# A change to a kernel

A Trainium2 kernel in Tile for eight cores. Each change is traced through the code before it is run; then its result is given, and at the end why.

## The inputs

From the reference program:

~~~python
D_MODEL = 1024
BATCH = 1
SEQ = 1024
DEPTH = 1
GLA_HEADS = 4
GLA_DK = D_MODEL // 2
GLA_DV = D_MODEL
GLA_HK = GLA_DK // GLA_HEADS
GLA_HV = GLA_DV // GLA_HEADS
GLA_RANK = 16
GLA_TAU = 16.0
GLA_CHUNK = 64
SB_HEADS = 8
SB_WIDTH = D_MODEL
SB_HD = SB_WIDTH // SB_HEADS
SB_BLOCK = 128
N_BRANCH = 2
EPS = 1e-6
SPLIT_SIZES = [GLA_DK, GLA_DK, GLA_DV, GLA_DV, GLA_RANK,
               SB_WIDTH, SB_WIDTH, SB_WIDTH, SB_WIDTH, N_BRANCH * D_MODEL]
SPLIT_IDX = [int(v) for v in np.cumsum(SPLIT_SIZES)[:-1]]
IN_COLS = int(sum(SPLIT_SIZES))
kernel_name = "gla_stickbreaking_gated_hybrid"
_drawn_inputs = setup_float32
def setup_float32(seed: int = 0) -> dict:
    key = jax.random.key(0)
    ks = jax.random.split(key, 12)
    f = jnp.float32
    x = jax.random.normal(ks[0], (BATCH, SEQ, D_MODEL), f)
    norm_g = 1.0 + 0.02 * jax.random.normal(ks[1], (D_MODEL,), f)
    w_in = jax.random.normal(ks[2], (D_MODEL, IN_COLS), f) * D_MODEL ** -0.5
    w_dec_up = jax.random.normal(ks[3], (GLA_RANK, GLA_DK), f) * GLA_RANK ** -0.5
    b_dec = 0.1 * jax.random.normal(ks[4], (GLA_DK,), f)
    gla_norm_g = 1.0 + 0.02 * jax.random.normal(ks[5], (GLA_HV,), f)
    w_pa = jax.random.normal(ks[6], (GLA_DV, D_MODEL), f) * GLA_DV ** -0.5
    w_pb = jax.random.normal(ks[7], (SB_WIDTH, D_MODEL), f) * SB_WIDTH ** -0.5
    b_gate = 0.01 * jax.random.normal(ks[8], (N_BRANCH * D_MODEL,), f)
    w_o = jax.random.normal(ks[9], (D_MODEL, D_MODEL), f) * D_MODEL ** -0.5
    final_g = 1.0 + 0.02 * jax.random.normal(ks[10], (D_MODEL,), f)
    return {"x": x, "norm_g": norm_g, "w_in": w_in, "w_dec_up": w_dec_up, "b_dec": b_dec,
            "gla_norm_g": gla_norm_g, "w_pa": w_pa, "w_pb": w_pb, "b_gate": b_gate,
            "w_o": w_o, "final_g": final_g}
def setup_float32(seed=0):
    import zlib
    import numpy as np
    out = dict(_drawn_inputs(seed))
    spreads = {}
    factors = {'norm_g': 3.724, 'b_dec': 4.247, 'gla_norm_g': 23.771, 'b_gate': 27.805, 'final_g': 8.518}
    for name, (base, spread) in spreads.items():
        noise = np.random.default_rng([zlib.crc32(name.encode()), seed]).standard_normal(out[name].shape)
        drawn = base * np.exp(spread * noise) if base else spread * noise
        out[name] = __import__('jax').numpy.asarray(drawn.astype(out[name].dtype))
    for name, factor in factors.items():
        out[name] = (out[name] * factor).astype(out[name].dtype)
    return out
def setup_inputs():
    return {k: jnp.asarray(v).astype(jnp.bfloat16) for k, v in setup_float32(0).items()}
~~~

## The kernel

This version passes the check below. Lines that stand in the diff are not repeated here, as marked.

~~~python
import contextlib
import math
import numpy as np
import concourse.bass as bass
import concourse.tile as tile
from concourse import mybir
from concourse.libnrt import PhysicalAddress, get_dma_mask_from_physical, logical_to_physical_core_id
AF = mybir.ActivationFunctionType
ALU = mybir.AluOpType
BF = mybir.dt.bfloat16
F32 = mybir.dt.float32
EPS = 1e-6
GROUPS = [list(range(8))]
def input_shard_spec():
    return {}
def rev(ap):
    dims = [list(d) for d in ap.ap]
    step, n = dims[-1]
    dims[-1] = [-step, n]
    return bass.AP(ap.tensor, ap.offset + step * (n - 1), dims)
def engines_for(src, dsts, n):
    used = {}
    load = [0] * 16
    order = sorted(dsts, key=lambda d: bin(get_dma_mask_from_physical(src, d)).count("1"))
    for d in order:
        legal = [e for e in range(16) if get_dma_mask_from_physical(src, d) >> e & 1]
        pick = sorted(legal, key=lambda e: (load[e], e))[:n]
        for e in pick:
            load[e] += 1
        used[d] = sum(1 << e for e in pick)
    return used
def kernel(tc, ins, outs):
    nc = tc.nc
    x, w_in = ins["x"], ins["w_in"]
    out = outs[0]
    x2d = x[0]
    pid = nc.partition_id()
    hid = nc.s_assert_within(pid >> 1, 0, 3, skip_runtime_bounds_check_because="partition id is below 8")
    par = pid & 1
    OFF_GQ, OFF_GV, OFF_GG, OFF_RK = 0, 1024, 2048, 3072
    OFF_SQ, OFF_SK, OFF_SV, OFF_SG, OFF_M = 3088, 4112, 5136, 6160, 7184
    SC = 128.0 ** -0.5
    def wcols(start, n):
        return w_in[:, bass.ds(start, n)].rearrange("(k p) c -> p k c", p=128)
    with (
        tc.sbuf_pool(name="const", bufs=1) as cp,
        tc.sbuf_pool(name="work", bufs=2) as wk,
        tc.psum_pool(name="ps", bufs=1) as ps,
        contextlib.ExitStack() as es,
    ):
        nc.scalar.preload_act_table_set("natural_log_exp_and_others")
        xall = cp.tile([128, 8, 1024], BF, name="xall", tag="big")
        wsq = cp.tile([128, 8, 128], BF, name="wsq", tag="wsq")
        wsk = cp.tile([128, 8, 128], BF, name="wsk", tag="wsk")
        wsg = cp.tile([128, 8, 128], BF, name="wsg", tag="wsg")
        wgx = cp.tile([128, 8, 128], BF, name="wgx", tag="wgx")
        wgg = cp.tile([128, 8, 128], BF, name="wgg", tag="wgg")
        wn = cp.tile([128, 8, 256], BF, name="wn")
        wrk = cp.tile([128, 8, 16], BF, name="wrk")
        wma = cp.tile([128, 8, 1024], BF, name="wma", tag="wma")
        wmb = cp.tile([128, 8, 1024], BF, name="wmb")
        wpa = cp.tile([128, 8, 1024], BF, name="wpa")
        wpb = cp.tile([128, 8, 1024], BF, name="wpb")
        gn = cp.tile([128, 8], BF, name="gn")
        gng = cp.tile([128, 1], BF, name="gng")
        bdec = cp.tile([128, 1], BF, name="bdec")
        bgate = cp.tile([128, 16], BF, name="bgate")
# ... lines 68 to 95 stand in the diff
        zmask = cp.tile([128, 128], BF, name="zmask")
        ones = cp.tile([128, 128], BF, name="ones")
        neghalf = cp.tile([128, 8], F32, name="neghalf")
        epsb = cp.tile([128, 1], F32, name="epsb")
        scmask = cp.tile([128, 16, 64], BF, name="scmask")
        nc.gpsimd.memset(ones[:], 1.0)
        nc.gpsimd.memset(epsb[:], EPS)
        nc.gpsimd.memset(ident[:], 0.0)
        nc.gpsimd.affine_select(out=ident[:], in_=ident[:], compare_op=ALU.not_equal, fill=1.0,
                                base=0, pattern=[[-1, 128]], channel_multiplier=1)
        nc.gpsimd.memset(zmask[:], 0.0)
        nc.gpsimd.affine_select(out=zmask[:], in_=zmask[:], compare_op=ALU.is_gt, fill=-30000.0,
                                base=0, pattern=[[-1, 128]], channel_multiplier=1)
        nc.gpsimd.memset(scmask[:], 1.0)
        nc.gpsimd.memset(scmask[:, :, 0:1], 0.0)
        nc.gpsimd.memset(cmask[:], 1.0)
        nc.gpsimd.affine_select(out=cmask[:], in_=cmask[:], compare_op=ALU.is_ge, fill=0.0,
# ... lines 113 to 157 stand in the diff
        nc.scalar.activation(out=rcol[:], in_=pss[:, 0:8], func=AF.Ln, scale=1.0 / 1024, bias=epsb[:])
        nc.scalar.activation(out=rcol[:], in_=rcol[:], func=AF.Exp, scale=-0.5)
# ... lines 160 to 232 stand in the diff
                base = arm.logical - rank
                items = items_of(rank)
                phys = [logical_to_physical_core_id(base + d, arm.node_id_4, trn_type="TRN2") for d, _, _ in items]
                masks = engines_for(int(arm) % 128, phys, n)
                trs = []
                for (d, o, i), ph in zip(items, phys):
                    pa = PhysicalAddress.from_phys(ph, node_id=arm.node_id_4)
                    trs.append(bass.RemoteDMATransfer(
                        dma_engine_mask=masks[ph], src=bass.Src(i),
                        dst=bass.Dst(o, rid=pa.rid, pnc=pa.pnc, write_sem=sem.sem)))
# ... lines 243 to 272 stand in the diff
                if c1 == L:
                    nc.tensor.matmul(z[:, L - 128 - c0:L - c0], lhsT=qT[:, il], rhs=kT[:, L - 128:L], start=True, stop=False)
# ... lines 275 to 292 stand in the diff
        kt = cp.tile([128, 8, 2, 64], BF, name="kt")
        q2 = cp.tile([128, 8, 2, 64], BF, name="q2")
        kd = cp.tile([128, 8, 2, 64], BF, name="kd")
        qe, ke = gx2[:, 0, :], gx2[:, 1, :]
        ke4 = ke.rearrange("p (a c b) -> p a c b", c=2, b=64)
        qe4 = qe.rearrange("p (a c b) -> p a c b", c=2, b=64)
        def gla_prep(h):
            a = slice(h * 4, h * 4 + 4)
            nc.gpsimd.tensor_tensor(out=kt[:, a, 0, :], in0=ke4[:, a, 0, :], in1=Pe[:, a, :].to_broadcast([128, 4, 64]), op=ALU.mult)
            nc.gpsimd.tensor_copy(kt[:, a, 1, :], ke4[:, a, 1, :])
            nc.gpsimd.tensor_tensor(out=kd[:, a], in0=kt[:, a], in1=Po[:, a, :].unsqueeze(2).to_broadcast([128, 4, 2, 64]), op=ALU.mult)
            nc.gpsimd.tensor_tensor(out=q2[:, a, 1, :], in0=qe4[:, a, 1, :], in1=Pe[:, a, :].to_broadcast([128, 4, 64]), op=ALU.mult)
            nc.gpsimd.tensor_copy(q2[:, a, 0, :], qe4[:, a, 0, :])
        ktf = kt[:].rearrange("p a c b -> p (a c b)")
        kdf = kd[:].rearrange("p a c b -> p (a c b)")
# ... lines 308 to 327 stand in the diff
            if b < 7:
                nc.tensor.matmul(pg[:, 256:384], lhsT=ktn[:], rhs=vg, start=True, stop=True)
                Sn = wk.tile([128, 128], F32, name="S")
                if S is None:
                    nc.vector.tensor_copy(Sn[:], pg[:, 256:384])
                else:
                    nc.vector.scalar_tensor_tensor(out=Sn[:], in0=S[:], scalar=PeP[:, b, :], in1=pg[:, 256:384],
                                                   op0=ALU.mult, op1=ALU.add)
                Sbn = wk.tile([128, 128], BF, name="Sb")
                nc.scalar.activation(out=Sbn[:], in_=Sn[:], func=AF.Copy)
                state[:] = [Sn, Sbn]
            osq = wk.tile([128, 128], BF, name="osq")
# ... lines 340 to 351 stand in the diff
            for c in range(4):
                blk = q * 4 + c
                for k in range(8):
                    wmx = wma if q < 2 else wmb
                    nc.tensor.matmul(p[:, c * 128:(c + 1) * 128], lhsT=wmx[:, k, (blk & 7) * 128:((blk & 7) + 1) * 128],
                                     rhs=hown[:, k, :], start=(k == 0), stop=(k == 7))
            for c in range(4):
# ... lines 359 to 409 stand in the diff
            nc.tensor.matmul(prn[:, h4 * 128:(h4 + 1) * 128], lhsT=rnb[:, h4, :], rhs=identf[:], start=True, stop=True)
        oa = cp.tile([128, 4, 2, 128], BF, name="oa", tag="wsq")
        prn3 = prn[:].rearrange("p (h t) -> p h t", h=4)
        rg4 = rgla[:].rearrange("p (h c) f -> p h c f", c=2)
        for c in range(2):
            nc.vector.tensor_tensor(out=oa[:, :, c, :], in0=rg4[:, :, c, 0:128], in1=prn3, op=ALU.mult)
        oa8 = oa[:].rearrange("p h c t -> p (h c) t")
        ya = cp.tile([128, 8, 128], BF, name="ya", tag="wsk")
        for q in range(2):
            p = mm_ps()
            for c in range(4):
                blk = q * 4 + c
                for k in range(8):
                    nc.tensor.matmul(p[:, c * 128:(c + 1) * 128], lhsT=wpa[:, k, blk * 128:(blk + 1) * 128],
                                     rhs=oa8[:, k, :], start=(k == 0), stop=(k == 7))
            nc.vector.tensor_tensor(out=ya[:, q * 4:q * 4 + 4, :], in0=p[:].rearrange("p (a t) -> p a t", a=4),
                                    in1=gates[:, q * 4:q * 4 + 4, :], op=ALU.mult)
        mT = cp.tile([128, 8, 128], BF, name="mT", tag="wgx")
        for q in range(2):
            p = mm_ps()
            for c in range(4):
                blk = q * 4 + c
# ... lines 432 to 438 stand in the diff
        x2 = cp.tile([128, 1024], F32, name="x2", tag="sp")
        fs = cp.tile([128, 2], F32, name="fs")
        sqj = cp.tile([128, 1024], BF, name="sqj", tag="wgg")
        for g in range(2):
            sl = slice(g * 512, (g + 1) * 512)
            p = mm_ps()
            for k in range(8):
                nc.tensor.matmul(p[:], lhsT=mT[:, k, :], rhs=wo[:, k, sl], start=(k == 0), stop=(k == 7))
            nc.vector.tensor_tensor(out=x2[:, sl], in0=p[:], in1=xown[:, sl], op=ALU.add)
            nc.scalar.activation(out=sqj[:, sl], in_=x2[:, sl], func=AF.Square, accum_out=fs[:, g:g + 1])
        fsum = cp.tile([128, 1], F32, name="fsum")
        nc.vector.tensor_tensor(out=fsum[:], in0=fs[:, 0:1], in1=fs[:, 1:2], op=ALU.add)
        nc.vector.tensor_scalar(out=fsum[:], in0=fsum[:], scalar1=1.0 / 1024, scalar2=EPS, op0=ALU.mult, op1=ALU.add)
        frs = cp.tile([128, 1], F32, name="frs")
        nc.gpsimd.tensor_tensor(out=frs[:], in0=fsum[:], in1=neghalf[:, 0:1], op=ALU.pow)
        yo = cp.tile([128, 1024], BF, name="yo", tag="wsg")
        nc.vector.scalar_tensor_tensor(out=yo[:], in0=x2[:], scalar=frs[:], in1=fg[:], op0=ALU.mult, op1=ALU.mult)
        send(s_y, lambda r: [(0, yall[:, r, :], yo[:])], 8)
        with tc.If(pid == 0):
            cc.wait_inc(s_y, 64, acquire=[yall[:]])
            o3 = out[0].rearrange("(r p) f -> p r f", p=128)
            for h in range(4):
                nc.sync.dma_start(out=o3[:, h * 2:h * 2 + 2, :], in_=yall[:, h * 2:h * 2 + 2, :])
~~~

## The check

Each version is built for the chip and then run in the instruction-level simulator with its race detector on. The run must end, and the outputs must be finite and agree with the reference within bounds. A version can fail by a data race, a semaphore race, a deadlock, NaN or inf, wrong values, a read of memory that it has not written, or a refusal by the build. The simulator fills memory that was never written with NaN and refuses most reads of bytes that still belong to an earlier tile. Tile gives a tile its slot at its first write; tiles of one tag take their slots in the order in which the code first writes them, while other ready work may be reordered; a deadlock over slots is found when the kernel is built. The race detector takes semaphore waits and drains, with what follows from them, as order. Queue order serves between TensorE's matmuls and transposes, except in the row-tile case below; on another engine it does not order a compute instruction's write after an earlier compute instruction's read, whatever the distance. It also counts as data races, when nothing orders them, two engines on one PSUM bank and 32-partition quadrant, reads included; two matmuls from different row tiles of one tiling mode into one bank and quadrant; and two Pool instructions in which different Q7 cores both read or both write the same 16 partitions, the cores being counted from each operand's start partition. A wait on an engine's compute instruction covers its earlier compute instructions. Most reads of SBUF or PSUM bytes last written under another tensor's name are refused, padding included.

## Change 1, to the kernel above

~~~diff
--- before.py
+++ after.py
@@ -68,28 +68,43 @@
         fg = cp.tile([128, 1024], BF, name="fg")
         wdec = cp.tile([16, 128], BF, name="wdec")
         xown = cp.tile([128, 1024], BF, name="xown")
+        def ld(out_, in_):
+            nc.sync.dma_start(out=out_, in_=in_)
+        def xt_load(k):
+            nc.sync.dma_start_transpose(out=xall[:, k, :], in_=x2d[:, k * 128:(k + 1) * 128])
+        def whalf(w, off, h):
+            nc.scalar.dma_start(out=w[:, h * 4:h * 4 + 4, :], in_=w_in[h * 512:h * 512 + 512, bass.ds(pid * 128 + off, 128)]
+                                .rearrange("(k p) c -> p k c", p=128))
+        table = np.zeros((2, 128, 2), np.float32)
+        table[0, :, 0], table[0, :, 1] = -1.0 / 16, math.log(SC)
+        table[1, :, 0], table[1, :, 1] = 1.0 / 16, 0.0
+        esl = cp.tile([128, 2], F32, name="esl")
+        whalf(wsq, OFF_SQ, 0)
+        xt_load(0)
         nc.scalar.dma_start(out=gn[:], in_=ins["norm_g"][:].rearrange("(k p) -> p k", p=128))
-        nc.sync.dma_start_transpose(out=xall[:, 0, :], in_=x2d[:, 0:128])
-        nc.scalar.dma_start(out=wsq[:], in_=wcols(pid * 128 + OFF_SQ, 128))
-        nc.scalar.dma_start(out=wsk[:], in_=wcols(pid * 128 + OFF_SK, 128))
-        for k in range(1, 8):
-            nc.sync.dma_start_transpose(out=xall[:, k, :], in_=x2d[:, k * 128:(k + 1) * 128])
-        nc.sync.dma_start(out=wrk[:], in_=wcols(OFF_RK, 16))
-        nc.sync.dma_start(out=wn[:, :, 0:128], in_=wcols(pid * 128 + OFF_SV, 128))
-        nc.sync.dma_start(out=wn[:, :, 128:256], in_=wcols(pid * 128 + OFF_GV, 128))
-        nc.sync.dma_start(out=wdec[:], in_=ins["w_dec_up"][:, bass.ds(hid * 128, 128)])
-        nc.sync.dma_start(out=bdec[:], in_=ins["b_dec"][bass.ds(hid * 128, 128)].unsqueeze(1))
-        nc.sync.dma_start(out=wgx[:], in_=wcols(hid * 128 + par * 512 + OFF_GQ, 128))
-        nc.sync.dma_start(out=wgg[:], in_=wcols(pid * 128 + OFF_GG, 128))
-        nc.sync.dma_start(out=wsg[:], in_=wcols(pid * 128 + OFF_SG, 128))
-        nc.sync.dma_start(out=gng[:], in_=ins["gla_norm_g"][bass.ds(par * 128, 128)].unsqueeze(1))
-        nc.sync.dma_start(out=bgate[:], in_=ins["b_gate"][:].rearrange("(b p) -> p b", p=128))
-        nc.sync.dma_start(out=xown[:], in_=x2d[bass.ds(pid * 128, 128), :])
-        nc.sync.dma_start(out=wma[:], in_=wcols(OFF_M, 1024))
-        nc.sync.dma_start(out=wmb[:], in_=wcols(OFF_M + 1024, 1024))
-        nc.sync.dma_start(out=wpa[:], in_=ins["w_pa"][:].rearrange("(k p) c -> p k c", p=128))
-        nc.sync.dma_start(out=wpb[:], in_=ins["w_pb"][:].rearrange("(k p) c -> p k c", p=128))
-        nc.sync.dma_start(out=fg[:], in_=ins["final_g"][:].partition_broadcast(128))
+        whalf(wsk, OFF_SK, 0)
+        xt_load(1)
+        xt_load(2)
+        whalf(wsq, OFF_SQ, 1)
+        xt_load(3)
+        whalf(wsk, OFF_SK, 1)
+        for k in range(4, 8):
+            xt_load(k)
+        ld(wrk[:], wcols(OFF_RK, 16))
+        ld(wdec[:], ins["w_dec_up"][:, bass.ds(hid * 128, 128)])
+        ld(bdec[:], ins["b_dec"][bass.ds(hid * 128, 128)].unsqueeze(1))
+        ld(wn[:, :, 0:128], wcols(pid * 128 + OFF_SV, 128))
+        ld(wn[:, :, 128:256], wcols(pid * 128 + OFF_GV, 128))
+        ld(esl[:], nc.inline_tensor(table, name="esltab")[bass.ds(par, 1)].rearrange("a p c -> (a p) c"))
+        ld(wgx[:], wcols(hid * 128 + par * 512 + OFF_GQ, 128))
+        ld(wsg[:], wcols(pid * 128 + OFF_SG, 128))
+        ld(wgg[:], wcols(pid * 128 + OFF_GG, 128))
+        ld(gng[:], ins["gla_norm_g"][bass.ds(par * 128, 128)].unsqueeze(1))
+        ld(bgate[:], ins["b_gate"][:].rearrange("(b p) -> p b", p=128))
+        def big(dst, src2d, h):
+            ld(dst[:, h * 2:h * 2 + 2, :], src2d[h * 256:h * 256 + 256, :].rearrange("(k p) c -> p k c", p=128))
+        wm_a, wm_b = w_in[:, OFF_M:OFF_M + 1024], w_in[:, OFF_M + 1024:OFF_M + 2048]
+        big(wma, wm_a, 0)
         ident = cp.tile([128, 128], BF, name="ident")
         identf = cp.tile([128, 128], F32, name="identf")
         cmask = cp.tile([128, 128], F32, name="cmask")
@@ -113,45 +128,62 @@
                                 base=0, pattern=[[1, 128]], channel_multiplier=-1)
         nc.gpsimd.memset(neghalf[:], -0.5)
         nc.gpsimd.tensor_copy(identf[:], ident[:])
-        table = np.zeros((2, 128, 2), np.float32)
-        table[0, :, 0], table[0, :, 1] = -1.0 / 16, math.log(SC)
-        table[1, :, 0], table[1, :, 1] = 1.0 / 16, 0.0
-        esl = cp.tile([128, 2], F32, name="esl")
-        nc.scalar.dma_start(out=esl[:], in_=nc.inline_tensor(table, name="esltab")[bass.ds(par, 1)].rearrange("a p c -> (a p) c"))
-        nbdec = cp.tile([128, 1], F32, name="nbdec")
-        nc.gpsimd.tensor_scalar(out=nbdec[:], in0=bdec[:], scalar1=-1.0, scalar2=None, op0=ALU.mult)
-        gngf = cp.tile([128, 1], F32, name="gngf")
-        nc.gpsimd.tensor_copy(gngf[:], gng[:])
-        bgf = cp.tile([128, 16], F32, name="bgf")
-        nc.gpsimd.tensor_copy(bgf[:], bgate[:])
         gnf = cp.tile([128, 8], F32, name="gnf")
+        def tile_ps(tag, bufs):
+            return ps.tile([128, 512], F32, tag=tag, bufs=bufs, name=tag)
+        def mm_ps():
+            return tile_ps("mm", 2)
+        u = cp.tile([128, 8, 1024], BF, name="u")
+        nat = cp.tile([128, 8, 256], BF, name="nat")
+        gx = cp.tile([128, 1024], BF, name="gx")
+        gx2 = cp.tile([128, 2, 1024], BF, name="gx2")
+        rgla = cp.tile([128, 8, 130], BF, name="rgla")
+        rsb = cp.tile([128, 8, 128], BF, name="rsb")
+        yall = cp.tile([128, 8, 1024], BF, name="yall", tag="big")
+        cc = es.enter_context(tc.collective(replica_groups=GROUPS, shared_outs=[gx2[:], rgla[:], rsb[:], yall[:]], sems=4))
+        s_gx, s_gla, s_sb, s_y = cc.sems
+        es.enter_context(tc.manual_schedule(engines={
+            mybir.EngineType.PE, mybir.EngineType.Activation, mybir.EngineType.DVE,
+            mybir.EngineType.Pool, mybir.EngineType.SP}))
+        warm = wk.tile([128, 512], BF, name="warm", tag="gl")
+        nc.vector.memset(warm[:], 0.0)
+        pw = tile_ps("og", 2)
+        for _ in range(9):
+            nc.tensor.matmul(pw[:], lhsT=warm[:, 0:128], rhs=warm[:], start=True, stop=True)
         nc.vector.tensor_copy(gnf[:], gn[:])
-        def mm_ps():
-            return ps.tile([128, 512], F32, tag="mm", bufs=2, name="mm")
-        u = cp.tile([128, 8, 1024], BF, name="u")
-        acc = None
         pq = [mm_ps() for g in range(2)]
-        pk = [ps.tile([128, 512], F32, tag="z", bufs=2, name="z") for g in range(2)]
+        pk = [tile_ps("z", 2) for g in range(2)]
+        sqs, accs = [], []
+        def add_sq(k):
+            if k == 0:
+                accs.append(sqs[0])
+                return
+            an = wk.tile([128, 1024], BF, name="acc", tag="A", bufs=2)
+            nc.vector.tensor_tensor(out=an[:], in0=accs[-1][:], in1=sqs[k][:], op=ALU.add)
+            accs.append(an)
+        qT = cp.tile([128, 1024], BF, name="qT")
+        kT = cp.tile([128, 1024], BF, name="kT")
         for k in range(8):
-            sq = wk.tile([128, 1024], BF, name="sq", tag="spb", bufs=2)
+            sq = wk.tile([128, 1024], BF, name="sq", tag="spb", bufs=3)
             nc.scalar.activation(out=sq[:], in_=xall[:, k, :], func=AF.Square)
+            sqs.append(sq)
             nc.vector.tensor_scalar(out=u[:, k, :], in0=xall[:, k, :], scalar1=gnf[:, k:k + 1], scalar2=None, op0=ALU.mult)
-            if acc is None:
-                acc = sq
-            else:
-                an = wk.tile([128, 1024], BF, name="acc", tag="A", bufs=2)
-                nc.vector.tensor_tensor(out=an[:], in0=acc[:], in1=sq[:], op=ALU.add)
-                acc = an
+            if k > 0:
+                add_sq(k - 1)
             for w, p in ((wsq, pq), (wsk, pk)):
                 for g in range(2):
                     nc.tensor.matmul(p[g][:], lhsT=w[:, k, :], rhs=u[:, k, g * 512:(g + 1) * 512],
                                      start=(k == 0), stop=(k == 7))
-        prk = ps.tile([128, 512], F32, tag="o", bufs=1, name="po")
+        nc.vector.tensor_copy(qT[:, 0:512], pq[0][:])
+        add_sq(7)
+        acc = accs[-1]
+        nc.vector.tensor_copy(qT[:, 512:1024], pq[1][:])
+        prk = tile_ps("og", 2)
         for i in range(8):
             for k in range(8):
                 nc.tensor.matmul(prk[:, i * 16:(i + 1) * 16], lhsT=u[:, k, i * 128:(i + 1) * 128], rhs=wrk[:, k, :],
                                  start=(k == 0), stop=(k == 7))
-        pss = ps.tile([128, 512], F32, tag="g", bufs=1, name="pg")
+        pss = tile_ps("og", 2)
         for i in range(8):
             nc.tensor.matmul(pss[:, i:i + 1], lhsT=acc[:, i * 128:(i + 1) * 128], rhs=ones[:, 0:1], start=True, stop=True)
         rcol = cp.tile([128, 8], F32, name="rcol")
@@ -160,73 +192,86 @@
         rq = cp.tile([128, 2, 8], F32, name="rq")
         nc.gpsimd.tensor_scalar(out=rq[:, 0, :], in0=rcol[:], scalar1=SC, scalar2=None, op0=ALU.mult)
         nc.gpsimd.tensor_scalar(out=rq[:, 1, :], in0=rcol[:], scalar1=-SC, scalar2=None, op0=ALU.mult)
+        nbdec = cp.tile([128, 1], F32, name="nbdec")
+        nc.gpsimd.tensor_scalar(out=nbdec[:], in0=bdec[:], scalar1=-1.0, scalar2=None, op0=ALU.mult)
         rkn = cp.tile([128, 8, 16], BF, name="rkn")
         nc.vector.tensor_tensor(out=rkn[:], in0=prk[:, 0:128].rearrange("p (a b) -> p a b", a=8),
                                 in1=rcol[:].unsqueeze(2).to_broadcast([128, 8, 16]), op=ALU.mult)
-        rbc = cp.tile([128, 1024], F32, name="rbc")
-        rbl = cp.tile([128, 1024], F32, name="rbl", tag="f4")
-        for g in range(2):
-            sl = slice(g * 512, (g + 1) * 512)
-            pb = ps.tile([128, 512], F32, tag=("g", "o")[g], bufs=1, name="pb")
-            nc.tensor.matmul(pb[:], lhsT=ones[:], rhs=acc[:, sl], start=True, stop=True)
-            nc.scalar.activation(out=rbl[:, sl], in_=pb[:], func=AF.Ln, scale=1.0 / 1024, bias=epsb[:])
-            nc.scalar.activation(out=rbc[:, sl], in_=rbl[:, sl], func=AF.Exp, scale=-0.5)
-        qT = cp.tile([128, 1024], BF, name="qT")
-        kT = cp.tile([128, 1024], BF, name="kT")
-        for g in range(2):
-            sl = slice(g * 512, (g + 1) * 512)
-            nc.vector.tensor_copy(qT[:, sl], pq[g][:])
-        for g in range(2):
-            sl = slice(g * 512, (g + 1) * 512)
-            nc.vector.tensor_tensor(out=kT[:, sl], in0=pk[g][:], in1=rbc[:, sl], op=ALU.mult)
+        def nat_mm(i):
+            pn = mm_ps()
+            for k in range(8):
+                nc.tensor.matmul(pn[:, 0:256], lhsT=u[:, k, i * 128:(i + 1) * 128], rhs=wn[:, k, :],
+                                 start=(k == 0), stop=(k == 7))
+            return pn
+        def nat_ev(i, pn):
+            nc.vector.tensor_scalar(out=nat[:, i, :], in0=pn[:, 0:256], scalar1=rcol[:, i:i + 1], scalar2=None, op0=ALU.mult)
+        pn0 = nat_mm(0)
         rkT = cp.tile([16, 1024], BF, name="rkT")
         tpr = ps.tile([128, 8, 128], BF, tag="tp", bufs=2, name="tp")
         for i in range(8):
             nc.tensor.transpose(tpr[0:16, i, :], rkn[:, i, :], ident[:])
         nc.vector.tensor_copy(rkT[:], tpr[0:16, :, :].rearrange("p a b -> p (a b)"))
+        nat_ev(0, pn0)
+        pn1 = nat_mm(1)
         sp = cp.tile([128, 1024], F32, name="sp", tag="sp")
         for g in range(2):
-            pd = mm_ps()
+            pd = tile_ps("tp", 2)
             nc.tensor.matmul(pd[:], lhsT=wdec[:], rhs=rkT[:, g * 512:(g + 1) * 512], start=True, stop=True)
             nc.scalar.activation(out=sp[:, g * 512:(g + 1) * 512], in_=pd[:], func=AF.Softplus,
                                  bias=nbdec[:], scale=-1.0)
+        nat_ev(1, pn1)
+        pbs = []
+        for g in range(2):
+            pb = tile_ps("og", 2)
+            nc.tensor.matmul(pb[:], lhsT=ones[:], rhs=acc[:, g * 512:(g + 1) * 512], start=True, stop=True)
+            pbs.append(pb)
+        pn2 = nat_mm(2)
         bc = cp.tile([128, 16, 64], F32, name="bc", tag="bc")
         bcf = bc[:].rearrange("p a b -> p (a b)")
         nc.vector.tensor_tensor_scan(out=bcf, data0=scmask[:].rearrange("p a b -> p (a b)"), data1=sp[:],
                                      initial=0.0, op0=ALU.mult, op1=ALU.add)
-        E = cp.tile([128, 1024], F32, name="E", tag="f4")
-        nc.scalar.activation(out=E[:], in_=bcf, func=AF.Exp, scale=esl[:, 0:1], bias=esl[:, 1:2])
-        Pl = cp.tile([128, 8, 2], F32, name="Pl")
-        nc.scalar.activation(out=Pl[:], in_=bc[:, :, 63].rearrange("p (a c) -> p a c", c=2), func=AF.Exp, scale=-1.0 / 16)
-        Pe, Po = Pl[:, :, 0:1], Pl[:, :, 1:2]
-        PeP = cp.tile([128, 8, 1], F32, name="PeP")
-        nc.gpsimd.tensor_tensor(out=PeP[:], in0=Pe, in1=Po, op=ALU.mult)
-        rE = cp.tile([128, 1024], F32, name="rE", tag="sp")
-        nc.gpsimd.tensor_tensor(out=rE[:], in0=E[:], in1=rbc[:], op=ALU.mult)
-        nat = cp.tile([128, 8, 256], BF, name="nat")
-        for i in range(8):
-            pn = mm_ps()
-            for k in range(8):
-                nc.tensor.matmul(pn[:, 0:256], lhsT=u[:, k, i * 128:(i + 1) * 128], rhs=wn[:, k, :],
-                                 start=(k == 0), stop=(k == 7))
-            nc.vector.tensor_scalar(out=nat[:, i, :], in0=pn[:, 0:256], scalar1=rcol[:, i:i + 1], scalar2=None, op0=ALU.mult)
-        def proj(w, g):
-            p = mm_ps()
+        rbc = cp.tile([128, 1024], F32, name="rbc")
+        rbl = cp.tile([128, 1024], F32, name="rbl", tag="f4")
+        for g in range(2):
+            sl = slice(g * 512, (g + 1) * 512)
+            nc.scalar.activation(out=rbl[:, sl], in_=pbs[g][:], func=AF.Ln, scale=1.0 / 1024, bias=epsb[:])
+        for g in range(2):
+            sl = slice(g * 512, (g + 1) * 512)
+            nc.scalar.activation(out=rbc[:, sl], in_=rbl[:, sl], func=AF.Exp, scale=-0.5)
+        nat_ev(2, pn2)
+        pn3 = nat_mm(3)
+        nat_ev(3, pn3)
+        def proj(w, g, tag="mm"):
+            p = tile_ps(tag, 2)
             for k in range(8):
                 nc.tensor.matmul(p[:], lhsT=w[:, k, :], rhs=u[:, k, g * 512:(g + 1) * 512],
                                  start=(k == 0), stop=(k == 7))
             return p
-        gx2 = cp.tile([128, 2, 1024], BF, name="gx2")
-        rgla = cp.tile([128, 8, 130], BF, name="rgla")
-        rsb = cp.tile([128, 8, 128], BF, name="rsb")
-        yall = cp.tile([128, 8, 1024], BF, name="yall", tag="big")
-        cc = es.enter_context(tc.collective(replica_groups=GROUPS, shared_outs=[gx2[:], rgla[:], rsb[:], yall[:]], sems=4))
-        s_gx, s_gla, s_sb, s_y = cc.sems
-        gx = cp.tile([128, 1024], BF, name="gx")
-        for g in range(2):
-            sl = slice(g * 512, (g + 1) * 512)
-            p = proj(wgx, g)
-            nc.vector.tensor_tensor(out=gx[:, sl], in0=p[:], in1=rE[:, sl], op=ALU.mult)
+        pgx = [proj(wgx, g, "tp") for g in range(2)]
+        for g in range(2):
+            sl = slice(g * 512, (g + 1) * 512)
+            nc.vector.tensor_tensor(out=kT[:, sl], in0=pk[g][:], in1=rbc[:, sl], op=ALU.mult)
+        E = cp.tile([128, 1024], F32, name="E", tag="f4")
+        rE = cp.tile([128, 1024], F32, name="rE", tag="sp")
+        Pl = cp.tile([128, 8, 2], F32, name="Pl")
+        nc.scalar.activation(out=Pl[:], in_=bc[:, :, 63].rearrange("p (a c) -> p a c", c=2), func=AF.Exp, scale=-1.0 / 16)
+        for g in range(2):
+            sl = slice(g * 512, (g + 1) * 512)
+            nc.scalar.activation(out=E[:, sl], in_=bcf[:, sl], func=AF.Exp, scale=esl[:, 0:1], bias=esl[:, 1:2])
+        for g in range(2):
+            sl = slice(g * 512, (g + 1) * 512)
+            nc.vector.tensor_tensor(out=rE[:, sl], in0=E[:, sl], in1=rbc[:, sl], op=ALU.mult)
+            nc.vector.tensor_tensor(out=gx[:, sl], in0=pgx[g][:], in1=rE[:, sl], op=ALU.mult)
+        Pe, Po = Pl[:, :, 0:1], Pl[:, :, 1:2]
+        PeP = cp.tile([128, 8, 1], F32, name="PeP")
+        nc.gpsimd.tensor_tensor(out=PeP[:], in0=Pe, in1=Po, op=ALU.mult)
+        hown = cp.tile([128, 8, 128], BF, name="hown")
+        own = bass.ds(pid * 128, 128)
+        nc.gpsimd.tensor_tensor(out=hown[:], in0=u[:, :, own], in1=rbc[:, own].unsqueeze(1).to_broadcast([128, 8, 128]), op=ALU.mult)
+        gngf = cp.tile([128, 1], F32, name="gngf")
+        nc.gpsimd.tensor_copy(gngf[:], gng[:])
+        bgf = cp.tile([128, 16], F32, name="bgf")
+        nc.gpsimd.tensor_copy(bgf[:], bgate[:])
         def send(sem, items_of, n):
             for arm in tc.SwitchCoreId([mybir.EngineType.Pool], n=128):
                 rank = arm.logical % 8
@@ -243,30 +288,35 @@
                 cc.remote_dma_fused(trs)
         send(s_gx, lambda r: [(r & 6, gx2[:, r & 1, :], gx[:]), (r | 1, gx2[:, r & 1, :], gx[:])], 8)
         cc.wait_inc(s_gx, 16, acquire=[gx2[:]])
+        def hold(t):
+            nc.gpsimd.memset(t, 0.0)
+        hold(wma[0:1, 2, 0:1])
+        for h in range(1, 4):
+            big(wma, wm_a, h)
+        for h in range(4):
+            big(wmb, wm_b, h)
+        for h in range(4):
+            big(wpa, ins["w_pa"], h)
         sgg = cp.tile([128, 1024], BF, name="sgg")
         ssg = cp.tile([128, 1024], BF, name="ssg")
         def gate(w, dst, g):
             sl = slice(g * 512, (g + 1) * 512)
             p = proj(w, g)
-            gl = wk.tile([128, 512], BF, name="gl")
+            gl = wk.tile([128, 512], BF, name="gl", tag="gl")
             nc.vector.tensor_tensor(out=gl[:], in0=p[:], in1=rbc[:, sl], op=ALU.mult)
             sgt = wk.tile([128, 512], BF, name="sgt")
             nc.scalar.activation(out=sgt[:], in_=gl[:], func=AF.Sigmoid)
-            nc.gpsimd.tensor_tensor(out=dst[:, sl], in0=gl[:], in1=sgt[:], op=ALU.mult)
-        for g in range(2):
-            gate(wgg, sgg, g)
+            nc.vector.tensor_tensor(out=dst[:, sl], in0=gl[:], in1=sgt[:], op=ALU.mult)
         osb = cp.tile([128, 8, 128], BF, name="osb")
-        def sb_front(i):
+        sbst = {}
+        def sb_z(i):
             L = (i + 1) * 128
             il = slice(i * 128, (i + 1) * 128)
             sm = wk.tile([128, 1024], F32, name="sm")
-            spb = wk.tile([128, 1024], BF, name="spb", tag="spb")
-            PB = wk.tile([128, 1026], BF, name="PB")
-            A = wk.tile([128, 1024], BF, name="A", tag="A")
-            nc.gpsimd.memset(PB[:, L + 1:L + 2], 1.0)
+            spb = wk.tile([128, 1024], BF, name="spb", tag="spb", bufs=3)
             for c0 in range(0, L, 512):
                 c1 = min(L, c0 + 512)
-                z = ps.tile([128, 512], F32, tag="z", bufs=2, name="z")
+                z = tile_ps("z", 2)
                 d0 = min(c1, L - 128)
                 if d0 > c0:
                     nc.tensor.matmul(z[:, 0:d0 - c0], lhsT=qT[:, il], rhs=kT[:, c0:d0], start=True, stop=True)
@@ -275,18 +325,29 @@
                     nc.tensor.matmul(z[:, L - 128 - c0:L - c0], lhsT=ident[:], rhs=zmask[:], start=False, stop=True)
                 nc.scalar.activation(out=sm[:, c0:c1], in_=z[:, 0:c1 - c0], func=AF.Sigmoid, scale=rq[:, 1, i:i + 1])
                 nc.scalar.activation(out=spb[:, c0:c1], in_=z[:, 0:c1 - c0], func=AF.Sigmoid, scale=rq[:, 0, i:i + 1])
+            sbst[i] = (sm, spb)
+        def sb_scan(i):
+            L = (i + 1) * 128
+            sm, spb = sbst[i]
+            PB = wk.tile([128, 1026], BF, name="PB")
+            nc.vector.memset(PB[:, L + 1:L + 2], 1.0)
             nc.vector.tensor_tensor_scan(out=rev(PB[:, 1:L + 1]), data0=rev(sm[:, 0:L]), data1=rev(sm[:, 0:L]),
                                          initial=1.0, op0=ALU.mult, op1=ALU.bypass)
+            A = wk.tile([128, 1024], BF, name="A", tag="A")
             nc.vector.tensor_tensor(out=A[:, 0:L], in0=spb[:, 0:L], in1=PB[:, 2:L + 2], op=ALU.mult)
-            return A
-        def sb_back(i, A):
-            il = slice(i * 128, (i + 1) * 128)
+            sbst[i] = A
+        def sb_t(i):
+            A = sbst[i]
             ta = ps.tile([128, 8, 128], BF, tag="tp", bufs=2, name="tp")
             for j in range(i + 1):
                 nc.tensor.transpose(ta[:, j, :], A[:, j * 128:(j + 1) * 128], ident[:])
             AT = wk.tile([128, 8, 128], BF, name="AT")
             nc.scalar.activation(out=AT[:, 0:i + 1, :], in_=ta[:, 0:i + 1, :], func=AF.Copy)
-            po = ps.tile([128, 512], F32, tag="o", bufs=1, name="po")
+            sbst[i] = AT
+        def sb_av(i):
+            AT = sbst[i]
+            il = slice(i * 128, (i + 1) * 128)
+            po = tile_ps("og", 2)
             for j in range(i + 1):
                 nc.tensor.matmul(po[:, 0:128], lhsT=nat[:, j, 0:128], rhs=AT[:, j, :], start=(j == 0), stop=(j == i))
             nc.vector.tensor_tensor(out=osb[:, i, :], in0=po[:, 0:128], in1=ssg[:, il], op=ALU.mult)
@@ -308,20 +369,26 @@
         q2f = q2[:].rearrange("p a c b -> p (a c b)")
         ogla = cp.tile([128, 8, 130], BF, name="ogla")
         state = [None, None]
-        def gla_block(b):
+        gst = {}
+        def gla_a(b):
             bl = slice(b * 128, (b + 1) * 128)
-            S, Sb = state
-            pg = ps.tile([128, 512], F32, tag="g", bufs=1, name="pg")
+            pg = tile_ps("og", 2)
             nc.tensor.matmul(pg[:, 0:64], lhsT=ke[:, bl], rhs=qe[:, b * 128:b * 128 + 64], start=True, stop=True)
             nc.tensor.matmul(pg[:, 64:128], lhsT=ktf[:, bl], rhs=qe[:, b * 128 + 64:b * 128 + 128], start=True, stop=True)
             at = wk.tile([128, 128], BF, name="at")
             nc.vector.tensor_tensor(out=at[:], in0=pg[:, 0:128], in1=cmask[:], op=ALU.mult)
-            vg = nat[:, b, 128:256]
+            ktn = None
             if b < 7:
                 tk = ps.tile([128, 8, 128], BF, tag="tp", bufs=2, name="tp")
                 nc.tensor.transpose(tk[:, 0, :], kdf[:, bl], ident[:])
                 ktn = wk.tile([128, 128], BF, name="ktn")
                 nc.scalar.activation(out=ktn[:], in_=tk[:, 0, :], func=AF.Copy)
+            gst[b] = (pg, at, ktn)
+        def gla_b(b):
+            bl = slice(b * 128, (b + 1) * 128)
+            S, Sb = state
+            pg, at, ktn = gst[b]
+            vg = nat[:, b, 128:256]
             nc.tensor.matmul(pg[:, 128:256], lhsT=vg, rhs=at[:], start=True, stop=(b == 0))
             if b > 0:
                 nc.tensor.matmul(pg[:, 128:256], lhsT=Sb[:], rhs=q2f[:, bl], start=False, stop=True)
@@ -340,12 +407,12 @@
             nc.scalar.activation(out=osq[:], in_=pg[:, 128:256], func=AF.Square)
             nc.vector.scalar_tensor_tensor(out=ogla[:, b, 0:128], in0=pg[:, 128:256], scalar=gngf[:],
                                            in1=sgg[:, bl], op0=ALU.mult, op1=ALU.mult)
+            gst[b] = (pg, osq)
+        def gla_c(b):
+            pg, osq = gst[b]
             nc.tensor.matmul(pg[:, 384:385], lhsT=osq[:], rhs=ones[:, 0:1], start=True, stop=True)
             nc.vector.tensor_copy(ogla[:, b, 128:129], pg[:, 384:385])
             nc.vector.tensor_tensor(out=ogla[:, b, 129:130], in0=pg[:, 384:385], in1=ogla[:, b, 128:129], op=ALU.subtract)
-        hown = cp.tile([128, 8, 128], BF, name="hown")
-        own = bass.ds(pid * 128, 128)
-        nc.gpsimd.tensor_tensor(out=hown[:], in0=u[:, :, own], in1=rbc[:, own].unsqueeze(1).to_broadcast([128, 8, 128]), op=ALU.mult)
         gates = cp.tile([128, 16, 128], BF, name="gates", tag="bc")
         def mgate(q):
             p = mm_ps()
@@ -359,51 +426,93 @@
                 blk = q * 4 + c
                 nc.scalar.activation(out=gates[:, blk, :], in_=p[:, c * 128:(c + 1) * 128], func=AF.Sigmoid,
                                      bias=bgf[:, blk:blk + 1])
+        sb_z(7)
+        for i in range(4, 8):
+            nat_ev(i, nat_mm(i))
         gla_prep(0)
-        A7 = sb_front(7)
+        gla_prep(1)
         gate(wsg, ssg, 1)
-        A6 = sb_front(6)
-        sb_back(7, A7)
+        sb_z(6)
+        sb_scan(7)
         gate(wsg, ssg, 0)
-        gla_prep(1)
-        gla_block(0)
-        A5 = sb_front(5)
-        sb_back(6, A6)
-        gla_block(1)
+        sb_t(7)
+        gate(wgg, sgg, 0)
+        gla_a(0)
+        sb_av(7)
+        sb_z(5)
+        sb_scan(6)
+        gla_b(0)
+        gate(wgg, sgg, 1)
+        sb_t(6)
+        gla_a(1)
+        gla_c(0)
         mgate(0)
-        A4 = sb_front(4)
-        sb_back(5, A5)
-        gla_block(2)
+        sb_av(6)
+        gla_b(1)
+        sb_z(4)
+        sb_scan(5)
+        gla_a(2)
+        gla_c(1)
         mgate(1)
-        A3 = sb_front(3)
-        sb_back(4, A4)
-        gla_block(3)
+        sb_t(5)
+        gla_b(2)
         wo = cp.tile([128, 8, 1024], BF, name="wo", tag="wma")
-        nc.sync.dma_start(out=wo[:], in_=ins["w_o"][:].rearrange("(k p) c -> p k c", p=128))
+        sb_z(3)
+        sb_scan(4)
+        gla_a(3)
+        gla_c(2)
         mgate(2)
-        A2 = sb_front(2)
-        sb_back(3, A3)
-        gla_block(4)
+        sb_av(5)
+        sb_t(4)
+        gla_b(3)
+        sb_z(2)
+        sb_scan(3)
+        gla_a(4)
+        gla_c(3)
         mgate(3)
-        gla_block(5)
-        A1 = sb_front(1)
-        sb_back(2, A2)
-        gla_block(6)
-        A0 = sb_front(0)
-        sb_back(1, A1)
-        gla_block(7)
+        sb_av(4)
+        sb_t(3)
+        gla_b(4)
+        sb_z(1)
+        sb_scan(2)
+        gla_a(5)
+        gla_c(4)
+        sb_av(3)
+        sb_t(2)
+        gla_b(5)
+        sb_z(0)
+        sb_scan(1)
+        sb_scan(0)
+        gla_a(6)
+        gla_c(5)
+        sb_av(2)
+        sb_t(1)
+        sb_t(0)
+        gla_b(6)
+        gla_a(7)
+        gla_c(6)
+        sb_av(1)
+        gla_b(7)
+        sb_av(0)
+        gla_c(7)
         send(s_gla, lambda r: [(d, rgla[:, r, :], ogla[:, d, :]) for d in range(8)], 2)
         cc.wait_inc(s_gla, 16, acquire=[rgla[:]])
-        sb_back(0, A0)
         send(s_sb, lambda r: [(d, rsb[:, r, :], osb[:, d, :]) for d in range(8)], 2)
         cc.wait_inc(s_sb, 16, acquire=[rsb[:]])
+        hold(wpb[0:1, 0, 0:1])
+        for h in range(4):
+            big(wpb, ins["w_pb"], h)
+        for h in range(4):
+            big(wo, ins["w_o"], h)
+        ld(xown[:], x2d[bass.ds(pid * 128, 128), :])
+        ld(fg[:], ins["final_g"][:].partition_broadcast(128))
         ss4 = cp.tile([128, 4], F32, name="ss4")
         nc.vector.tensor_reduce(out=ss4[:], in_=rgla[:, :, 128:130].rearrange("p (h c) o -> p h c o", c=2),
                                 axis=mybir.AxisListType.XY, op=ALU.add)
         nc.vector.tensor_scalar(out=ss4[:], in0=ss4[:], scalar1=1.0 / 256, scalar2=EPS, op0=ALU.mult, op1=ALU.add)
         rn = cp.tile([128, 4], F32, name="rn")
         nc.gpsimd.tensor_tensor(out=rn[:], in0=ss4[:], in1=neghalf[:, 0:4], op=ALU.pow)
-        rnb = wk.tile([128, 4, 128], F32, name="rnb", bufs=1)
+        rnb = wk.tile([128, 4, 128], F32, name="rnb", tag="sm")
         nc.gpsimd.tensor_copy(rnb[:], rn[:].unsqueeze(2).to_broadcast([128, 4, 128]))
         prn = mm_ps()
         for h4 in range(4):
@@ -432,7 +541,7 @@
                 for k in range(8):
                     nc.tensor.matmul(p[:, c * 128:(c + 1) * 128], lhsT=wpb[:, k, blk * 128:(blk + 1) * 128],
                                      rhs=rsb[:, k, :], start=(k == 0), stop=(k == 7))
-            yb = wk.tile([128, 4, 128], BF, name="yb")
+            yb = wk.tile([128, 4, 128], BF, name="yb", tag="sgt")
             nc.vector.tensor_tensor(out=yb[:], in0=p[:].rearrange("p (a t) -> p a t", a=4),
                                     in1=gates[:, 8 + q * 4:12 + q * 4, :], op=ALU.mult)
             nc.vector.tensor_tensor(out=mT[:, q * 4:q * 4 + 4, :], in0=yb[:], in1=ya[:, q * 4:q * 4 + 4, :], op=ALU.add)
~~~

### Trace

1. Hunks in order.
 - Hunk 1: input loads reordered. `wsq`/`wsk` load in halves on the ACT queue, `esl` moves to SP, `wma` loads only `k` 0:2, and the loads of `wmb`, `wpa`, `wpb`, `xown`, `fg` leave this place.
 - Hunk 2: `tc.collective` and `tc.manual_schedule` (PE, ACT, DVE, Pool, SP) open before the compute. There are new `warm`/`pw` matmuls, `spb` gets 3 slots, and PSUM tags become `mm`, `z`, `og`, `tp` with 2 each.
 - Hunk 3: `nat`, `sp`, `rbc`, `kT`, `E`, `rE`, `gx` are reordered; `rE` moves to DVE.
 - Hunk 4: `hold` memsets and late weight loads; the stick-breaking front is split into `sb_z`/`sb_scan`.
 - Hunks 5-7: `sb_t`/`sb_av`, and `gla_a`/`gla_b`/`gla_c`.
 - Hunk 8: new call order, late `wpb`, `wo`, `xown`, `fg`; `rnb` uses tag `sm`.
 - Hunk 9: `yb` uses tag `sgt`.

2. Loads. `whalf(w, off, h)` reads rows `h*512` to `h*512+511`, split `(k p)` into 4 by 128, and writes `w[:, h*4:h*4+4, :]`. For h=1 that is k=4..7, rows 512..1023, as `wcols` gives. `big` with h=3 reads rows 768..1023 into k 6:8. Four calls cover all eight k of `wmb`, `wpa`, `wpb`, `wo`. `wma` gets h=0 early and `range(1, 4)` later. All transposes are still issued from SP alone, so the Trainium skill's DMA page on two transposing streams is not engaged. No byte is left unloaded.

3. `hold(wma[0:1, 2, 0:1])` writes one element that `big(wma, wm_a, 1)` (k 2:4) overwrites. Could the zero survive? It is an overlap on one tile, so the DMA waits for the memset and lands last. `hold(wpb[0:1, 0, 0:1])` lies in h=0 of `wpb` likewise. Both start at partition 0 in SBUF, legal on Pool. Readers come after: `mgate(0)` for `wma`, the final `wpb` loop for `wpb`.

4. PSUM space. `mm` 2, `z` 2, `tp` 2, `og` 2 are eight tiles of 2 KiB each (512 fp32, or 8*128 bf16). The Trainium skill's PSUM page gives 8 banks of 2 KiB per partition. It fits exactly.

5. PSUM slots in the first part, taken in code order.
 - `pq` holds both `mm` slots until the two `qT` copies; `pn0` follows them. `pn1` takes the other slot, and `pn2` follows `nat_ev(0)`.
 - `pk` holds both `z` slots until `kT`, and `sb_z(7)` is later.
 - `og`: `pw`, then `prk`, then `pss` in `pw`'s slot. The two `pb` tiles follow `rkn` and the `rcol` Ln in the code.
 - `tp`: `tpr`, `pd` g=0, `pd` g=1 (after the `rkT` copy), then two `pgx` after the Softplus reads. They are held to the `gx` products with no other `tp` tile between.
 Every allocation has its releasers earlier in the code.

6. `og` in the main part: is a third tile ever live? `gla_a(0)` takes one, `sb_av(7)` the other and frees it at `osb`. `gla_a(1)` runs while `pg(0)` is live, because `gla_c(0)` follows it. Live: pg0, pg1. `gla_c(0)` frees pg0, and `sb_av(6)` uses that slot. Middle trip: `gla_a(4)` with pg3 live, then `gla_c(3)`, then `sb_av(4)`. End: `gla_a(7)` with pg6, `gla_c(6)`, `sb_av(1)`, `gla_b(7)`, `sb_av(0)`, `gla_c(7)`. The count never passes 2. Strict rotation would want pg0's slot for pg1; slots come from a free pool, so pg1 takes the slot of po7.

7. SBUF rings.
 - `spb`, 3 slots: `sq3` needs `sq0`, last read by `add_sq(1)` in trip k=2; `sq7` needs `sq4`, read by `add_sq(4)` at k=5.
 - `A`, 2 slots: each `an` frees its predecessor; `acc` ends with the `pb` matmuls, before A7. Scans 1 and 0 run together after `sb_t(2)`: two live.
 - `sm`, 2 slots: z7 and z6, then `sb_scan(7)` before `sb_z(5)`; z0 comes after `sb_scan(2)`.
 - `AT`: t1 and t0 follow `sb_av(2)`: two live.
 - `at`, `ktn`, `osq`: at most two live.
 No slot cycle appears.

8. Shared tags and growth. `spb` grows 2048 bytes; `rnb` loses its own 2048 and `yb` its two slots of 1024. `rnb` (2048) fits `sm` (4096), `yb` (1024) fits `sgt` (1024), and `warm` (1024) equals `gl`. The printed net is a decrease.

9. First-use order. `sgg[:, 0:512]` is written by `gate(wgg, sgg, 0)` before `gla_b(0)`; the upper half comes before `gla_b(4)`. `ssg` g=1 precedes `sb_av(7)`, g=0 precedes `sb_av(3)`. `nat` 4..7 is written before `sb_av(7)`. `sb_scan` writes `PB[:, L+1:L+2]` and, through `rev`, columns 1..L; `A` reads 2..L+1. `osb[:, 0]` comes from `sb_av(0)`, before `send(s_sb)`. `gngf`, `bgf`, `nbdec`, `esl` all precede their readers.

10. Engine order under `manual_schedule`: can in-order queues block in a ring? DVE's `dst` product waits for ACT's `sgt`, which waits for DVE's earlier `gl`. PE's `gla_a(0)` waits for Pool's `gla_prep`, which waits for `s_gx`. Every core's `gx` send depends only on earlier code. SP's `wma` h=1 waits for Pool's `hold`, after the same semaphore wait. These edges run backward in program order, so they form no ring.

11. Accumulation flags. In `gla_b` the 128:256 group has `start` then `Sb` with no other start between them on PE. `gla_c` starts column 384 later, when earlier groups of pg are done. `first_mm` clears bits and not data, so finished columns stand (the Trainium skill's PSUM page). ACT's `osq` and DVE's `ogla` read the same bank; Tile serialises two engines on one bank within a tile.

12. `yall` shares tag `big` (one slot) with `xall`, and `tc.collective` now names `yall[:]` before the code reads `xall`. Does this lock up or let peers overwrite `xall`? A peer writes `yall` only in `send(s_y)`, after its `s_gla` and `s_sb` waits. Those need this core's last sends, long after `sq` and `u` have consumed `xall`. That orders the data. If opening the collective itself needed the slot, `xall`'s readers need `gn`, DMAs, ACT and DVE only, with no later Pool instruction. A ready step on Pool could then still proceed. What the opening emits, and on which engine, is not shown. A slot is given at first write.

13. Pool and DVE operands. `rE` on DVE reads two SBUF tensors at partition 0. `warm` and `PB` memsets are legal DVE writes. Pool's operands `rq`, `hown`, `kt` are all SBUF. The sent counts stay 16, 16, 16 and 64 with the same item lists.

14. Weighing. Slots, values, first writes and exchange counts all close. The riskiest access is `yall` in the slot of `xall`, closed by `send(s_y, ...)` behind `cc.wait_inc(s_sb, 16, ...)`; the next is the two-slot `og` ring, closed by `gla_c(b)` standing before the following `sb_av`. What remains is a build-time slot deadlock from the early collective, which no printed line establishes. The forecast is a pass.

Verdict before the run: it passes the check (chance of passing: 70 in 100).

### Result

The version passed the check.

## Why change 1 passed

A near version was refused by the build:

~~~text
ValueError: Not enough space for pool "work" with 37.0625 kb per partition, max_allocated=0 in MemoryType.SB. There was 36.5625 kb per partition left
Pool allocated at kernel.py:63
~~~

From that version to this one:

~~~diff
--- before.py
+++ after.py
@@ -129,10 +129,4 @@
         nc.gpsimd.memset(neghalf[:], -0.5)
         nc.gpsimd.tensor_copy(identf[:], ident[:])
-        nbdec = cp.tile([128, 1], F32, name="nbdec")
-        nc.gpsimd.tensor_scalar(out=nbdec[:], in0=bdec[:], scalar1=-1.0, scalar2=None, op0=ALU.mult)
-        gngf = cp.tile([128, 1], F32, name="gngf")
-        nc.gpsimd.tensor_copy(gngf[:], gng[:])
-        bgf = cp.tile([128, 16], F32, name="bgf")
-        nc.gpsimd.tensor_copy(bgf[:], bgate[:])
         gnf = cp.tile([128, 8], F32, name="gnf")
         def tile_ps(tag, bufs):
@@ -199,4 +193,6 @@
         nc.gpsimd.tensor_scalar(out=rq[:, 0, :], in0=rcol[:], scalar1=SC, scalar2=None, op0=ALU.mult)
         nc.gpsimd.tensor_scalar(out=rq[:, 1, :], in0=rcol[:], scalar1=-SC, scalar2=None, op0=ALU.mult)
+        nbdec = cp.tile([128, 1], F32, name="nbdec")
+        nc.gpsimd.tensor_scalar(out=nbdec[:], in0=bdec[:], scalar1=-1.0, scalar2=None, op0=ALU.mult)
         rkn = cp.tile([128, 8, 16], BF, name="rkn")
         nc.vector.tensor_tensor(out=rkn[:], in0=prk[:, 0:128].rearrange("p (a b) -> p a b", a=8),
@@ -273,4 +269,8 @@
         own = bass.ds(pid * 128, 128)
         nc.gpsimd.tensor_tensor(out=hown[:], in0=u[:, :, own], in1=rbc[:, own].unsqueeze(1).to_broadcast([128, 8, 128]), op=ALU.mult)
+        gngf = cp.tile([128, 1], F32, name="gngf")
+        nc.gpsimd.tensor_copy(gngf[:], gng[:])
+        bgf = cp.tile([128, 16], F32, name="bgf")
+        nc.gpsimd.tensor_copy(bgf[:], bgate[:])
         def send(sem, items_of, n):
             for arm in tc.SwitchCoreId([mybir.EngineType.Pool], n=128):
@@ -513,5 +513,5 @@
         rn = cp.tile([128, 4], F32, name="rn")
         nc.gpsimd.tensor_tensor(out=rn[:], in0=ss4[:], in1=neghalf[:, 0:4], op=ALU.pow)
-        rnb = wk.tile([128, 4, 128], F32, name="rnb", bufs=1)
+        rnb = wk.tile([128, 4, 128], F32, name="rnb", tag="sm")
         nc.gpsimd.tensor_copy(rnb[:], rn[:].unsqueeze(2).to_broadcast([128, 4, 128]))
         prn = mm_ps()
@@ -542,5 +542,5 @@
                     nc.tensor.matmul(p[:, c * 128:(c + 1) * 128], lhsT=wpb[:, k, blk * 128:(blk + 1) * 128],
                                      rhs=rsb[:, k, :], start=(k == 0), stop=(k == 7))
-            yb = wk.tile([128, 4, 128], BF, name="yb")
+            yb = wk.tile([128, 4, 128], BF, name="yb", tag="sgt")
             nc.vector.tensor_tensor(out=yb[:], in0=p[:].rearrange("p (a t) -> p a t", a=4),
                                     in1=gates[:, 8 + q * 4:12 + q * 4, :], op=ALU.mult)
~~~

The narrowest place is SBUF space for the pool `work`. The near version gave `rnb` a slot of its own (4 × 128 × 4 = 2048 bytes, `bufs=1`) and `yb` two slots of 4 × 128 × 2 = 1024 bytes. Its message says `work` needed 37.0625 KiB with 36.5625 KiB left, 0.5 KiB too much.

The passing version writes `tag="sm"` for `rnb` and `tag="sgt"` for `yb`. Those tags already have two slots of 4096 and 1024 bytes, so 4 KiB goes and `work` falls to 33.0625 KiB. The third slot of `spb` costs 2 KiB, and `warm` costs nothing because it shares `gl`. The rule that a tag's tiles share slots sized to the largest comes from the code's tags and Tile; the limit comes from the message.

The reuse is safe in order. `sm` was last read by `sb_scan(0)` and `sgt` by the product in `gate`, both earlier in the code than `rnb` and `yb`. The moved `nbdec`, `gngf` and `bgf` do not change the sum.

The other risk, `xall` and `yall` under tag `big`, is kept right by data. `yo` depends on `rgla` and `rsb`, which each core reads only after the counts of 16.

On a chip. No chip run of this version is shown, and a pass in the simulator leaves that open.

The trace in hindsight. The forecast was right. Steps 7 and 8 decided the part the near run exposes: "`rnb` (2048) fits `sm` (4096), `yb` (1024) fits `sgt` (1024)". The net of +2048, −2048 and −2048 recounts to −2048 bytes.

Step 10 is false where it says `hold` comes "after the same semaphore wait". `cc.wait_inc` executes nothing and holds no engine, and `wma` is not in its `acquire`, so the memset does not wait for `s_gx`. The conclusion that no ring forms survives.

The slot and first-use counts of steps 5 to 9 recount correctly. Step 12 left open what opening the collective emits, and step 6 assumed a free pool of slots; the passing build settles that neither deadlocks here.

To carry over. When a change adds a slot to a tag or a new tile in a nearly full pool, sum the tags in bytes, and check that any tile placed under an existing tag fits its slot and that the tag has a slot for each of its tiles live at the same time.
